# A change to a kernel

A Trainium2 kernel in raw Bass. Each change is traced through the code before it is run; then its result is given, and at the end why.

## The inputs

From the reference program:

~~~python
D_MODEL = 2048
BATCH = 1
SEQ = 256
DEPTH = 2
DEC_BATCH = 8
DEC_SEQ = 4
PAST_LEN = 2048
PAGE_SIZE = 128
EXPAND = 2
D_INNER = EXPAND * D_MODEL
N_AB = (DEPTH + 1) // 2
N_C = DEPTH // 2
CHUNK = 64
EPS = 1e-6
GLA_WIDTH = D_INNER // 2
GLA_HEADS = 4
GLA_DK = GLA_WIDTH // 2 // GLA_HEADS
GLA_DV = GLA_WIDTH // GLA_HEADS
GLA_QK = GLA_HEADS * GLA_DK
GLA_LOWRANK = 16
GLA_GATE_TEMP = 16.0
ML_WIDTH = D_INNER // 2
ML_HEADS = 4
ML_DK = ML_WIDTH // 2 // ML_HEADS
ML_DV = ML_WIDTH // ML_HEADS
ML_QK = ML_HEADS * ML_DK
ML_CONV = 4
AB_SPLITS = (GLA_QK, GLA_QK, GLA_WIDTH, GLA_WIDTH, GLA_LOWRANK,
             ML_QK, ML_QK, ML_WIDTH, ML_WIDTH, ML_WIDTH, ML_HEADS, ML_HEADS)
AB_IN = 2 * GLA_QK + 2 * GLA_WIDTH + GLA_LOWRANK + 2 * ML_QK + 3 * ML_WIDTH + 2 * ML_HEADS
SSD_HEAD_DIM = 64
SSD_HEADS = D_INNER // SSD_HEAD_DIM
SSD_GROUPS = 8
SSD_HPG = SSD_HEADS // SSD_GROUPS
SSD_STATE = 128
SSD_CONV = 4
SSD_CONV_DIM = D_INNER + 2 * SSD_GROUPS * SSD_STATE
~~~

The reference program's inputs, by name, type and shape:

~~~text
x_prompt: float32 [1, 256, 2048]
x_sample: float32 [8, 4, 2048]
state_gla: float32 [1, 8, 4, 256, 512]
state_mlstm_c: float32 [1, 8, 4, 256, 512]
state_mlstm_n: float32 [1, 8, 4, 256]
state_mlstm_m: float32 [1, 8, 4]
state_mlstm_conv: float32 [1, 8, 3, 2048]
state_ssm: float32 [1, 8, 64, 64, 128]
state_ssm_conv: float32 [1, 8, 3, 6144]
norm_ab: float32 [1, 2048]
w_in_ab: float32 [1, 2048, 14360]
gla_w_a2: float32 [1, 16, 1024]
gla_b_a: float32 [1, 1024]
gla_norm: float32 [1, 2048]
mlstm_conv_w: float32 [1, 4, 2048]
mlstm_conv_b: float32 [1, 2048]
mlstm_b_i: float32 [1, 4]
mlstm_b_f: float32 [1, 4]
mlstm_norm: float32 [1, 2048]
w_out_ab: float32 [1, 4096, 2048]
norm_c: float32 [1, 2048]
w_in_c: float32 [1, 2048, 10304]
ssd_conv_w: float32 [1, 4, 6144]
ssd_conv_b: float32 [1, 6144]
ssd_dt_bias: float32 [1, 64]
ssd_a_log: float32 [1, 64]
ssd_d: float32 [1, 64]
ssd_norm: float32 [1, 4096]
w_out_c: float32 [1, 4096, 2048]
final_norm: float32 [2048]
~~~

## The kernel

This version passes the check below. Parts that the changes do not touch are left out, as marked.

~~~python
from contextlib import ExitStack
import concourse.bass as bass
import numpy as np
from concourse import mybir
from concourse.alu_op_type import AluOpType as ALU
F32 = mybir.dt.float32
F32R = mybir.dt.float32r
U32 = mybir.dt.uint32
ACT = mybir.ActivationFunctionType
P = 128
D = 2048
TP, NB, TD = 256, 8, 4
TS = NB * TD
T = TP + TS
S0 = TP
KT = D // P
# ... lines 17 to 26 left out
C_NAB, C_NC, C_FN, C_GN, C_MN, C_BA, C_MCB = 0, 16, 32, 48, 64, 80, 88
# ... lines 28 to 31 left out
class Steps:
    def __init__(self, eng, sem):
        self.eng, self.sem, self.n = eng, sem, 0
    def then_wait(self, ins):
        ins.then_inc(self.sem, 1)
        self.n += 1
        self.eng.wait_ge(self.sem, self.n)
    def restart(self):
        self.eng.sem_clear(self.sem)
        self.n = 0
class Core:
    def __init__(self, nc, ctx):
        self.nc, self.ctx = nc, ctx
        sb, ps = self.sb, self.ps
        self.xn_hi = sb("xn_hi", [P, KT, T], F32R)
        self.xn_lo = sb("xn_lo", [P, KT, T], F32R)
# ... lines 48 to 50 left out
        self.ident = sb("ident", [P, P])
# ... lines 52 to 54 left out
        self.seg = sb("seg", [P, NB])
        self.fold = sb("fold", [P, TS])
        self.keep = sb("keep", [P, T])
        self.parT = sb("parT", [P, 640])
        self.bank = [ps(f"bank{i}", [P, 512]) for i in range(8)]
# ... lines 60 to 66 left out
def load_unit(sp, core, ws, quad, j, src):
    sp.wait_ge(ws["split"], quad * UNITS + (j + 1))
    sp.sem_inc(ws["turns"], 1)
# ... lines 70 to 74 left out
def split_lo_unit(dve, core, ws, quad, j):
    dve.wait_ge(ws["hi"], quad * UNITS + (j + 1))
    dve.tensor_tensor(core.w_lo[:, j], core.w_raw[:, j % RAW], core.w_hi[:, j].bitcast(F32),
                      ALU.subtract).then_inc(ws["split"], 1)
def project_unit(pe, core, ws, quad, j, hi, lo, kt0, banks, first, last):
    pe.wait_ge(ws["split"], quad * UNITS + (j + 1 + RAW))
    for m in range(2):
        for kk in range(UK):
# ... lines 83 to 85 left out
            e = last and j == UNITS - 1 and kk == UK - 1
# ... lines 87 to 96 left out
def rsqrt_act(act, out, var, steps):
    steps.then_wait(act.activation(out, var, ACT.Ln))
    return act.activation(out, out, ACT.Exp, scale=-0.5)
def rsqrt_newton(dve, r, var, tmp, steps):
    steps.then_wait(dve.tensor_tensor(tmp, r, r, ALU.mult))
    steps.then_wait(dve.scalar_tensor_tensor(tmp, tmp, -0.5, var, ALU.mult, ALU.mult))
    return dve.scalar_tensor_tensor(r, tmp, 1.5, r, ALU.add, ALU.mult)
def samples(ap, width=TD):
    return ap.rearrange("p (b t) -> p b t", t=width)
def samples2(ap, width=TD):
    return ap.rearrange("p k (b t) -> p k b t", t=width)
class NormJob:
    def __init__(self, core, sem, tag, xT, wcol, sq, var, r, tmp, y=None):
        self.core, self.xT, self.wcol, self.y = core, xT, wcol, y
# ... lines 111 to 116 stand in the diff
        sp.dma_start(dst[:, 4 * q:4 * q + 4], self.xT[:, 4 * q:4 * q + 4]).then_inc(self.stored[q], 16)
    def scalar_square(self, act, k, wait):
        if k >= 4:
            act.wait_ge(self.sq_free, k - 3)
        act.wait_ge(self.ready, wait)
        act.activation(self.sq[:, k % 4], self.xT[:, k], ACT.Square).then_inc(self.squared, 1)
    def vector_sum(self, dve, k, slot):
        dve.wait_ge(self.squared, k + 1)
        if isinstance(k, int) and k == 0:
            dve.tensor_copy(self.tmp[:], self.sq[:, slot]).then_inc(self.sq_free, 1)
        else:
            dve.wait_ge(self.sq_free, k)
            dve.tensor_tensor(self.tmp[:], self.tmp[:], self.sq[:, slot], ALU.add).then_inc(self.sq_free, 1)
    def tensor_total(self, pe, bank):
        pe.wait_ge(self.sq_free, KT)
        pe.matmul(bank[:, 0:T], self.core.ones[:], self.tmp[:], start=True, stop=True).then_inc(self.total, 1)
    def scalar_r(self, act, steps, then=None):
        act.wait_ge(self.var_ok, 1)
        rsqrt_act(act, self.r[:], self.var[:], steps).then_inc(self.r0, 1)
        if then is not None:
# ... lines 137 to 164 stand in the diff
        dve.tensor_tensor(c.xn_lo[:, k:k + 4], self.xT[:, k:k + 4], c.xn_hi[:, k:k + 4].bitcast(F32), ALU.subtract
                          ).then_inc(self.done, 1)
def gate_product(pe, core, hi, lo, out, normed, done):
    for k in range(KT):
        if k % 4 == 0:
            pe.wait_ge(normed, k // 4 + 1)
        pe.matmul(out, hi[:, k], core.xn_hi[:, k], start=k == 0, stop=False)
        pe.matmul(out, hi[:, k], core.xn_lo[:, k], start=False, stop=False)
        ins = pe.matmul(out, lo[:, k], core.xn_hi[:, k], start=False, stop=k == KT - 1)
    ins.then_inc(done, 1)
def gate_weights(core, ctx):
    return [core.sb("gate_" + n, [P, KT, 96], d, ctx) for n, d in (("w", F32), ("w_hi", F32R), ("w_lo", F32R))]
def setup(nc, core, io, scr, ws, gw):
    with ExitStack() as tmp:
        sb = lambda n, s, d=F32: core.sb(n, s, d, tmp)
        sem = lambda n: nc.alloc_semaphore(name="su_" + n)
        xr = sb("x_rows", [P, 3, D])
        xT = sb("su_xT", [P, KT, T])
        par = sb("par_rows", [P, 5, P])
        dsk = sb("d_skip", [32, 2])
        segw = sb("seg_wide", [P, 4, NB])
        sq, var, r, t1 = sb("su_sq", [P, 4, T]), sb("su_var", [P, T]), sb("su_r", [P, T]), sb("su_t", [P, T])
        x_in = [sem(f"x_in{q}") for q in range(4)]
        p_in, p_in_pool, made, dve_s, act_s, dex, tr, par_t = (
            sem(n) for n in ("par_in", "par_in_pool", "masks", "dve", "act", "d_wide", "x_turned", "par_turned"))
        ppar, msteps, gw_in, gw_hi, gw_lo, prod = (sem(n) for n in "par_pe pool gate_w_in gate_w_hi gate_w_lo product".split())
        norm = NormJob(core, sem, "norm", xT, C_NAB, sq, var, r, t1)
        block = tmp.enter_context(nc.Block())
        rows = lambda ap: ap.rearrange("o (t c) -> (o t) c", c=P)
        plan = [(rows(io["norm_ab"]), 0, 0), (rows(io["norm_c"]), 0, 16),
# ... lines 195 to 201 left out
        def _(sp):
# ... lines 203 to 210 left out
            for q in range(KT // 4):
                norm.store(sp, scr["x0T"], q)
        @block.gpsimd
        def _(pool):
            pool.memset(gw[0][:], 0.0).then_inc(msteps, 1)
            pool.memset(core.ident[:], 0.0)
            pool.memset(core.tri[:], 1.0)
            pool.memset(core.smask[:], 1.0)
            pool.memset(segw[:], 1.0).then_inc(msteps, 1)
            pool.wait_ge(msteps, 2)
            pool.affine_select(out=core.ident[:], in_=core.ident[:], compare_op=ALU.not_equal, fill=1.0,
                               base=0, pattern=[[-1, P]], channel_multiplier=1)
            pool.affine_select(out=core.tri[:], in_=core.tri[:], compare_op=ALU.is_ge, fill=0.0,
                               base=0, pattern=[[1, P]], channel_multiplier=-1)
            sm, sg = samples(core.smask[:]), segw[:]
            pool.affine_select(out=sm, in_=sm, compare_op=ALU.is_ge, fill=0.0, base=96,
                               pattern=[[TD, NB], [1, TD]], channel_multiplier=-1)
            pool.affine_select(out=sg, in_=sg, compare_op=ALU.is_ge, fill=0.0, base=0,
                               pattern=[[-TS, 4], [-TD, NB]], channel_multiplier=1).then_inc(msteps, 1)
            pool.wait_ge(msteps, 3)
            pool.affine_select(out=sm, in_=sm, compare_op=ALU.is_ge, fill=0.0, base=-96,
                               pattern=[[-TD, NB], [0, TD]], channel_multiplier=1)
            pool.affine_select(out=sg, in_=sg, compare_op=ALU.is_ge, fill=0.0, base=TD - 1,
                               pattern=[[TS, 4], [TD, NB]], channel_multiplier=-1).then_inc(made, 1)
            for src, slot, row in plan[6:]:
                pool.dma_start(par[row:row + src.shape[0], slot], src).then_inc(p_in_pool, 16)
# ... lines 237 to 242 stand in the diff
            dve.memset(core.ones[:], 1.0)
            st.then_wait(dve.memset(core.keep[:], 1.0))
            dve.memset(core.keep[:, 0:1], 0.0)
            dve.memset(samples(core.keep[:, S0:T])[:, :, 0:1], 0.0)
            for k in range(KT):
                dve.wait_ge(tr, k + 1)
                dve.tensor_copy(xT[:, k], core.bank[k % 4][:, 0:T]).then_inc(norm.ready, 1)
                if k >= 2:
# ... lines 251 to 275 stand in the diff
        @block.scalar
        def _(act):
            st = Steps(act, act_s)
            for src, slot, row in plan[:6]:
                act.dma_start(par[row:row + src.shape[0], slot], src).then_inc(p_in, 16)
            act.dma_start(dsk[:], io["ssd_d"].rearrange("o (t two) -> (o t) two", two=2)).then_inc(p_in, 16)
            for k in range(KT):
                norm.scalar_square(act, k, k + 1)
            act.wait_ge(gw_in, 48)
            act.activation(gw[1][:], gw[0][:], ACT.Copy).then_inc(gw_hi, 1)
            act.sem_inc(ws["used"], UNITS)
            norm.scalar_r(act, st, lambda: split_hi(act, core, ws, 0))
        @block.tensor
        def _(pe):
            pe.wait_ge(made, 1)
            for k in range(KT):
                if k % 4 == 0:
                    pe.wait_ge(x_in[k // 4], 48)
                if k >= 4:
                    pe.wait_ge(norm.ready, k - 3)
                c = slice(k * P, (k + 1) * P)
                b = core.bank[k % 4]
                pe.transpose(b[:, 0:P], xr[:, 0, c], core.ident[:])
                pe.transpose(b[:, P:2 * P], xr[:, 1, c], core.ident[:])
                pe.transpose(b[:, S0:T], xr[0:TS, 2, c], core.ident[0:TS, 0:TS]).then_inc(tr, 1)
            norm.tensor_total(pe, core.bank[4])
            pe.wait_ge(dex, 1)
            for s, n in ((0, 104), (1, 128), (2, 96), (3, 96), (4, 48)):
                if s >= 2:
                    pe.wait_ge(par_t, s - 1)
                pe.transpose(core.bank[6 + s % 2][:, (s // 2) * P:(s // 2) * P + n], par[0:n, s],
                             core.ident[0:n, 0:n]).then_inc(ppar, 1)
            pe.wait_ge(gw_lo, 1)
            gate_product(pe, core, gw[1], gw[2], core.bank[7][0:96, 0:T], norm.done, prod)
# ... lines 310 to 315 left out
class Gates0:
    def __init__(self, core, sem, io, out, scr, g, ctx, skip, gap):
        self.core, self.io, self.out, self.scr, self.g = core, io, out, scr, g
# ... lines 319 to 323 left out
        self.bif, self.m0, self.dex = sb("ml_bias", [4, 8]), sb("ml_m0", [4, NB]), sb("dec_exp", [4, NB])
# ... lines 325 to 328 left out
        (self.s_in, self.n_in, self.ag_d, self.gps, self.u_d, self.sp_d, self.fu_d, self.fl_d, self.rows_d, self.dx_d, self.tps,
         self.gc_d, self.saved, self.done) = (sem("g0_" + n) for n in (
             "small_in n_in ag gate_psum u softplus f_u f_softplus rows decay turned gcum saved done").split())
# ... lines 332 to 339 left out
    def gpsimd(self, pool):
        out, scr, m = self.out, self.scr, self.m
        pool.wait_ge(self.rows_d, 1)
        pool.dma_start(scr["ml_rows"], self.R[:]).then_inc(self.saved, 16)
        pool.dma_start(out["mm_p"][0].rearrange("b h -> h b"), m[:, TP - 1:TP]).then_inc(self.saved, 16)
        pool.dma_start(out["mm_s"][0].rearrange("b h -> h b"),
                       samples(m[:, S0:T])[:, :, TD - 1]).then_inc(self.saved, 16)
        pool.wait_ge(self.gc_d, 8)
        pool.dma_start(scr["gcum"], self.au[:]).then_inc(self.saved, 16)
        pool.wait_ge(self.saved, 64)
    def scalar(self, act, at, st):
        if at == (0, 0):
            act.wait_ge(self.fu_d, 1)
            st.then_wait(act.activation(self.fa[:], self.fr[:], ACT.Abs))
            st.then_wait(act.activation(self.fa[:], self.fa[:], ACT.Exp, scale=-1.0))
# ... lines 355 to 358 left out
        if at == (1, 0):
            st.then_wait(act.activation(self.au[:], self.au[:], ACT.Exp, scale=-1.0))
            act.wait_ge(self.rows_d, 1)
            act.activation(self.dex[:], self.R[:, R_DEC:R_N], ACT.Exp).then_inc(self.dx_d, 1)
        if at == (1, 1):
            act.activation(self.au[:], self.au[:], ACT.Ln, bias=1.0).then_inc(self.sp_d, 1)
    def tensor(self, pe, at):
        core, B = self.core, self.core.bank
# ... lines 367 to 374 left out
        if at == (0, 3):
            pe.wait_ge(self.n_in, 32)
            pe.wait_ge(self.u_d, 8)
            for t in range(16):
                pe.transpose(B[5][:, 24 * t:24 * t + 24], self.crow[:, t * P:(t + 1) * P], core.ident[0:24, 0:24])
            for t in range(8):
                i = pe.transpose(B[6][:, NB * t:NB * t + NB], self.g["nrow"][:, t * P:(t + 1) * P], core.ident[0:NB, 0:NB])
            i.then_inc(self.tps, 1)
        if at == (1, 3):
            pe.wait_ge(self.dx_d, 1)
            for j in range(3):
                pe.transpose(B[7][:, 4 * j:4 * j + 4], self.apad[:, j * P:(j + 1) * P], core.ident[0:4, 0:4])
            pe.transpose(B[7][0:NB, 16:20], self.dex[:], core.ident[0:4, 0:4]).then_inc(self.tps, 1)
    def vector(self, dve, at, st):
        core, g, B = self.core, self.g, self.core.bank
        ir, fr, fa, fc, a, am, M, m, big = (self.ir, self.fr, self.fa, self.fc, self.a, self.am, self.M, self.m, self.big)
        m0, R, apad, mn, au = self.m0, self.R, self.apad, self.mn, self.au
        if at is None:
            st.then_wait(dve.tensor_scalar(big[:], core.keep[0:4, :], 1.0, 3.0e38, ALU.subtract, ALU.mult))
# ... lines 394 to 398 left out
            dve.tensor_scalar(fr[:], fr[:], self.bif[:, 1:2], None, ALU.add).then_inc(self.fu_d, 1)
# ... lines 400 to 404 left out
        if at == (0, 2):
            dve.wait_ge(self.fu_d, 1)
            dve.wait_ge(self.fl_d, 1)
            st.then_wait(dve.scalar_tensor_tensor(fr[:], fr[:], 0.0, fa[:], ALU.min, ALU.subtract))
            st.then_wait(dve.tensor_tensor_scan(fc[:], core.keep[0:4, :], fr[:], 0.0, ALU.mult, ALU.add))
            dve.memset(apad[:, TP:384], 0.0)
            st.then_wait(dve.tensor_tensor(a[:], ir[:], fc[:], ALU.subtract))
# ... lines 412 to 416 left out
        if at == (0, 3):
            st.then_wait(dve.tensor_tensor_scan(M[:], big[:], am[:], 0.0, ALU.add, ALU.max))
            st.then_wait(dve.tensor_tensor(m[:], fc[:], M[:], ALU.add))
            Ms = samples(M[:, S0:T])
            last = Ms[:, :, TD - 1:TD].broadcast_to([4, NB, TD])
# ... lines 422 to 426 left out
            dve.tensor_tensor(R[:, R_DEC:R_N], m0[:], Ms[:, :, TD - 1], ALU.subtract).then_inc(self.rows_d, 1)
        if at == (1, 3):
            dve.wait_ge(self.sp_d, 1)
            st.then_wait(dve.scalar_tensor_tensor(mn[:], mn[:], 0.0, au[:], ALU.min, ALU.subtract))
        if at in ((2, 0), (2, 1)):
            for t in ((0, 1, 2, 3), (4, 5, 6, 7))[at[1]]:
                dve.tensor_tensor_scan(au[:, t], core.keep[:], mn[:, t], 0.0, ALU.mult, ALU.add).then_inc(self.gc_d, 1)
        if at == (2, 2):
# ... lines 435 to 439 left out
            dve.sem_inc(self.done, 1)
G_QI, G_QR, G_QE, G_KI, G_KF, G_N = 0, T, T + 192, T + 224, T + 608, 2 * T + 608
UPD = 16
def ab_mixers(nc, core, io, out, scr, g, ws):
    with ExitStack() as tmp:
        sb = lambda n, s, d=F32: core.sb(n, s, d, tmp)
        sem = lambda n: nc.alloc_semaphore(name="ab_" + n)
# ... lines 447 to 464 left out
        CP = 3 + TP + NB * 7
        CL = CP - 3
        oT, wide = sb("oT", [P, 4, T]), sb("wide", [P, 2, 4, CP])
# ... lines 468 to 486 left out
        gw = sb("out_dt_w", [P, KT, 64])
        cqf = cq[:].rearrange("p m c -> p (m c)")
        op.place([cqf[:, c:c + 2 * T].rearrange("p (m t) -> p m t", t=T) for c in (0, 2 * T)] + [Ek[:], kf[:]], *bufs[:2])
        rest = OutRest(nc, core, sem, io, out, scr, op, gw, *bufs[2:], None)
# ... lines 491 to 546 left out
        def pool_wait(pool, sm, value):
            pool.wait_ge(sm, value)
            pool.sem_inc(s["pool_w"], 1)
# ... lines 550 to 594 left out
        def _(pool):
            g0.gpsimd(pool)
            load_gates(pool, 0)
            pool_wait(pool, g0.done, 1)
# ... lines 599 to 682 left out
        def t_pv(pe, ml, h, H):
# ... lines 684 to 688 left out
            for f in range(4):
# ... lines 690 to 693 left out
                mm(bk[:, S0:T], state_rows(ml)[:, c], core.fold[:], start=False, stop=True).then_inc(s["o_psum"], 1)
# ... lines 695 to 787 left out
        def a_e0(act, part, h, st):
            if part == "gla":
                act.wait_ge(s["gates_taken"], h + 1)
                st.then_wait(act.activation(Ek[:], DD[:, :, 0:T], ACT.Exp, scale=-1.0 / 16))
                act.activation(DD[:], DD[:], ACT.Exp, scale=1.0 / 16).then_inc(s["e_exp"], 1)
# ... lines 793 to 801 left out
        def a_part(act, slot, ml, h, H, st):
            if slot == 0:
# ... lines 804 to 809 left out
                if ml:
                    act.wait_ge(s["o_ready"], H)
                    act.activation(sq, act_b[:, 4:8], ACT.Tanh, scale=0.5).then_inc(s["tanh_o"], 1)
                if not (isinstance(H, int) and H == 0):
                    act.wait_ge(s["o_ready"], H)
                act.activation(tz, act_b[:, 8:12], ACT.Tanh, scale=0.5).then_inc(s["tanh_z"], 1)
# ... lines 816 to 852 left out
        def _(act):
            st = Steps(act, s["act"])
            act.sem_inc(s["proj_free"], 2)
# ... lines 856 to 901 left out
        def v_gla_factors(dve, h, st):
# ... lines 903 to 905 left out
            prod = lambda c0, n, x: dve.tensor_tensor(DD[:, :, c0:c0 + n], DD[:, :, c0:c0 + n], x, ALU.mult)
# ... lines 907 to 917 left out
        def v_stacks(dve, ml, h, H, st):
            for stack, x, order in ((ks4, kf[:, :, S0:T], (0, 0, 1)), (vs4, act_b[:, (0 if ml else 4):(4 if ml else 8), S0:T], (0, 1, 0))):
# ... lines 920 to 925 left out
                st.then_wait(dve.tensor_tensor(r4[:, :, TS * i:TS * i + TS], x, stack[:, :, 0:TS], ALU.subtract))
# ... lines 927 to 973 left out
        def v_ml_factors(dve, h, st):
# ... lines 975 to 978 left out
            st.then_wait(dve.tensor_tensor(qe[:], qv[:, :, S0:T], mlb[:, R_M0:R_DEC].unsqueeze(1).broadcast_to([P, 2, TS]), ALU.mult))
# ... lines 980 to 991 left out
        def v_part(dve, slot, ml, h, H, st):
            if slot == 0:
# ... lines 994 to 1012 left out
                st.then_wait(dve.tensor_scalar(wn[:], core.parT[:, bass.ds(h * 4 + c0, 4)], 0.5, None, ALU.mult))
            if slot == 1:
# ... lines 1015 to 1018 left out
                dve.tensor_tensor(k3m[:], B[6][0:96, 0:DK].unsqueeze(1).broadcast_to([96, NB, DK]),
                                  core.seg[0:96].unsqueeze(2).broadcast_to([96, NB, DK]), ALU.mult).then_inc(s["k_rows"], 1)
                if ml:
# ... lines 1022 to 1025 left out
                    dve.sem_inc(s["ml_rows_used"], 1)
            if slot == 2 and ml:
# ... lines 1028 to 1033 left out
                dve.scalar_tensor_tensor(oT[:], sq, 1.0, oT[:], ALU.add, ALU.mult).then_inc(s["k_rest"], 1)
            if slot == 3:
                dve.wait_ge(s["o_sq"], H + 1)
                st.then_wait(dve.tensor_tensor(sq[:, 0:2], sq[:, 0:2], sq[:, 2:4], ALU.add))
                dve.tensor_tensor(sq[:, 0], sq[:, 0], sq[:, 1], ALU.add).then_inc(s["sq_sum"], 1)
                dve.wait_ge(s["rms"], H + 1)
                dve.tensor_scalar(var[:], B[6][:, 0:T], 1.0 / DV, EPS, ALU.mult, ALU.add).then_inc(s["var_ok"], 1)
                dve.wait_ge(s["tanh_z"], H + 1)
                dve.scalar_tensor_tensor(tz, tz, 1.0, act_b[:, 8:12], ALU.add, ALU.mult)
                if ml:
# ... lines 1044 to 1047 left out
                    dve.scalar_tensor_tensor(nout, g["nrow"][:, bass.ds(h * DK, DK)], g["dcol"][:, bass.ds(h, 1)],
                                             B[7][0:NB, DK:2 * DK], ALU.mult, ALU.add).then_inc(s["n_done"], 1)
# ... lines 1050 to 1055 left out
        def v_update(dve, H, i0, i1):
            for i in range(i0, i1):
                b, kt = i // 2, i % 2
                dve.wait_ge(s["upd"], H * UPD + (i + 1))
                dve.scalar_tensor_tensor(state[:, b, kt], state[:, b, kt], dec[:, kt, b:b + 1], B[4 + i % 4][:, :],
                                         ALU.mult, ALU.add).then_inc(s["upd_done"], 1)
# ... lines 1062 to 1078 left out
        def _(dve):
            st = Steps(dve, s["dve"])
            dve.sem_inc(s["upd_done"], 4)
            dve.memset(att[:], 0.0)
            st.then_wait(dve.memset(cq[:, :, 0:3], 0.0))
            for ml, h, q0, sml, sh, H in turns(dve):
# ... lines 1085 to 1124 left out
                if ml is not None:
                    dve.sem_inc(s["qk_used"], 1)
                    dve.sem_inc(s["e0"], 1)
                if ml:
                    dve.wait_ge(s["upd_done"], h * UPD + (4 * UPD + 4))
                    st.then_wait(dve.tensor_copy(dec[:], mlb[:, R_DEC:R_N].unsqueeze(1).broadcast_to([P, 2, NB])))
# ... lines 1131 to 1134 left out
class OutProj:
    def __init__(self, core, sem, io, scr, ws, last, par0):
        self.core, self.ws, self.last, self.par0 = core, ws, last, par0
        self.q0 = Q_OUT_C if last else Q_OUT_AB
        self.w = io["w_out_c" if last else "w_out_ab"][0].rearrange("(k p) c -> p k c", p=P)
        self.scr, self.x_src = scr, scr["x1T" if last else "x0T"]
# ... lines 1141 to 1145 left out
        self.pairs = [(core.bank[0], core.bank[1]), (core.bank[2], core.bank[3])]
    def place(self, slots, o2_hi, o2_lo):
        self.slots, self.o2_hi, self.o2_lo = slots, o2_hi, o2_lo
    def load_weights(self, sp, n, j):
        half, og = (n // OG, n % OG) if isinstance(n, int) else (1, n - OG)
        k = KT * half + UK * j
# ... lines 1152 to 1162 left out
    def low_o(self, dve, c):
        hi, lo = self.chunk(c)
        dve.wait_ge(self.o_high, c + 1)
        dve.tensor_tensor(lo, lo.bitcast(F32), hi.bitcast(F32), ALU.subtract).then_inc(self.o_split, 1)
# ... lines 1167 to 1173 left out
    def project(self, pe, n, j):
# ... lines 1175 to 1178 left out
        par = (n + self.par0) % 2 if isinstance(n, int) else None
        project_unit(pe, c, self.ws, n + self.q0, j, hi, lo, 0, self.pairs[par], True, True)
    def add_half(self, dve, og):
# ... lines 1182 to 1184 left out
        for m in range(2):
            ins = dve.tensor_tensor(x[:, m], pair[m][:, 0:T], x[:, m], ALU.add)
        ins.then_inc(self.summed, 1)
class OutRest:
    def __init__(self, nc, core, sem, io, out, scr, op, gw, xT, sq, var, r, t1, rows):
        self.nc, self.core, self.io, self.out, self.scr, self.op, self.gw = nc, core, io, out, scr, op, gw
        self.last, self.q0, self.xT, self.sq = op.last, op.q0 + OG, xT, sq
# ... lines 1192 to 1196 left out
        self.gw_in, self.gw_hi, self.gw_lo, self.prod = (sem("rest_" + n) for n in "gate_w_in gate_w_hi gate_w_lo product".split())
        self.wh, self.wl = (x[:].rearrange("p k t -> p (k t)")[:, 0:KT * 64].rearrange("p (k c) -> p k c", c=64)
                            for x in (op.o2_hi, op.o2_lo))
        self.norm = NormJob(core, sem, "rest_norm", xT, C_FN if self.last else C_NC, sq, var, r, t1, xT if self.last else None)
    def sync(self, sp):
        op, norm, io, out = self.op, self.norm, self.io, self.out
# ... lines 1203 to 1208 left out
        if self.last:
# ... lines 1210 to 1218 left out
                                     ).then_inc(self.saved[n % self.RS], 16)
            for i in range(self.RS):
                sp.wait_ge(self.saved[i], 16 * 12 // self.RS)
        else:
            for q in range(3):
                norm.store(sp, self.scr["x1T"], q)
            wc = io["w_in_c"][0].rearrange("(k p) c -> p k c", p=P)
            for j in range(UNITS):
                load_unit(sp, self.core, op.ws, Q_SSD, j, wc[:, UK * j:UK * j + UK, 4096:4096 + GW])
            norm.store(sp, self.scr["x1T"], 3)
    def gpsimd(self, pool):
        for i in range(4):
            pool.wait_ge(self.op.x_out[i], 32)
        pool.dma_start(self.xT[:], self.scr["xhT"]).then_inc(self.x_in, 16)
# ... lines 1233 to 1238 stand in the diff
            pe.wait_ge(op.summed, OG - 1 + og)
        else:
            pe.wait_ge(self.norm.ready, og * 2 - 2)
        for j in range(UNITS):
            if isinstance(og, int) and og == 0:
                pe.wait_ge(op.o_split, 4 + j + 1)
            project_unit(pe, self.core, op.ws, og + self.q0, j, op.o2_hi, op.o2_lo, 0, op.pairs[(par + op.par0) % 2], True, True)
    def tensor(self, pe):
        core, norm, xT = self.core, self.norm, self.xT
        B = core.bank
        self.t_group(pe, 0, 0)
        self.t_group(pe, 1, 1)
        with pe.Fori(1, OG // 2) as pr:
            self.t_group(pe, pr * 2, 0)
            self.t_group(pe, pr * 2 + 1, 1)
        norm.tensor_total(pe, B[4])
        if self.gw is not None:
            pe.wait_ge(self.gw_lo, 1)
# ... lines 1257 to 1263 stand in the diff
                        pe.wait_ge(self.y_rows[(n - 3) % 2], (n - 3) // 2 + 1)
                    for m in range(4):
                        w_ = P if j < 2 else TS
                        i = pe.transpose(B[5 + n % 3][0:w_, m * P:(m + 1) * P], xT[:, 4 * f + m, j * P:j * P + w_], core.ident[:])
                    i.then_inc(self.turned, 1)
    def rows_out(self, eng, copy, n):
        k = P if n % 3 < 2 else TS
        eng.wait_ge(self.turned, n + 1)
        if n >= self.RS:
            eng.wait_ge(self.saved[n % self.RS], 16 * (n // self.RS))
        copy(self.rows[0:k, n % self.RS], self.core.bank[5 + n % 3][0:k, :]).then_inc(self.y_rows[n % 2], 1)
    def a_squares(self, act, tiles, n):
        norm = self.norm
        for i in range(2):
            if not (isinstance(n, int) and n < 4):
                act.wait_ge(norm.sq_free, n + i - 3)
            act.wait_ge(norm.ready, n + i + 1)
            slot = (n + i) % 4 if isinstance(n, int) else tiles[1] + i
            act.activation(self.sq[:, slot:slot + 1], self.xT[:, bass.ds(n + i, 1)], ACT.Square).then_inc(norm.squared, 1)
    def scalar(self, act):
        core, ws, q0, norm = self.core, self.op.ws, self.q0, self.norm
        st = Steps(act, self.act_s)
# ... lines 1286 to 1288 left out
        with act.Fori(1, OG // 2 - 1) as pr:
            for par in range(2):
                split_hi(act, core, ws, pr * 2 + (q0 + par + 1))
                self.a_squares(act, (None, 2 * par), pr * 4 + 2 * par)
        for og in (OG - 2, OG - 1):
            if not (self.last and og == OG - 1):
                split_hi(act, core, ws, q0 + og + 1)
            self.a_squares(act, None, 2 * og)
        if self.gw is not None:
            act.wait_ge(self.gw_in, 16)
            act.wait_ge(ws["used"], (q0 + OG + 1) * UNITS)
            act.activation(self.wh, self.gw[:], ACT.Copy).then_inc(self.gw_hi, 1)
        norm.scalar_r(act, st)
        if self.last:
            for n in range(1, 12, 2):
                self.rows_out(act, lambda o, i: act.activation(o, i, ACT.Copy), n)
    def v_group(self, dve, og, par):
        op, norm = self.op, self.norm
        dve.wait_ge(op.ws["used"], og * UNITS + (self.q0 + 2) * UNITS)
        for m in range(2):
            x = self.xT[:, bass.ds(og * 2 + m, 1)].rearrange("p o t -> p (o t)")
            dve.tensor_tensor(x, op.pairs[(par + op.par0) % 2][m][:, 0:T], x, ALU.add).then_inc(norm.ready, 1)
    def v_sums(self, dve, n, slot):
        for i in range(2):
            self.norm.vector_sum(dve, n + i, slot + i)
    def vector(self, dve):
        core, ws, q0, norm = self.core, self.op.ws, self.q0, self.norm
        st = Steps(dve, self.dve_s)
        for og in range(2):
            split_lo(dve, core, ws, q0 + og + 1)
            if og == 0:
                dve.wait_ge(self.x_in, 16)
            self.v_group(dve, og, og)
            if og:
                self.v_sums(dve, 0, 0)
        with dve.Fori(1, OG // 2 - 1) as pr:
            for par in range(2):
                split_lo(dve, core, ws, pr * 2 + (q0 + par + 1))
                self.v_group(dve, pr * 2 + par, par)
                self.v_sums(dve, pr * 4 + (2 * par - 2), 2 - 2 * par)
        for og in (OG - 2, OG - 1):
            if not (self.last and og == OG - 1):
                split_lo(dve, core, ws, q0 + og + 1)
            self.v_group(dve, og, og % 2)
            self.v_sums(dve, 2 * og - 2, 2 - 2 * (og % 2))
        self.v_sums(dve, KT - 2, 2)
        if self.gw is not None:
# ... lines 1336 to 1342 stand in the diff
def rest_buffers(core, tag, ctx, last, skip):
    sb = lambda n, s, d=F32: core.sb(f"{tag}_{n}", s, d, ctx)
    o2_hi, o2_lo = sb("o_hi", [P, KT, T], F32R), sb("o_lo", [P, KT, T], F32R)
    if skip:
        sb("skip", [P, skip // 4])
    xT, sq = sb("xT", [P, KT, T]), sb("sq", [P, 4, T])
    var, r, t1 = (sb(n, [P, T]) for n in ("var", "r", "t1"))
    return o2_hi, o2_lo, xT, sq, var, r, t1, (sb("rows", [P, 4, 512]) if last else None)
K_C0, K_C1, K_CS, K_C01, K_D0, K_D1, K_DS, K_W0, K_W1, K_ES, K_N = range(11)
def layer1_buffers(core, ctx):
    return dict(hist=core.sb("ssd_history", [P, CT, 24], F32, ctx), cols=core.sb("ssd_cols", [P, K_N, SSD_H], F32, ctx))
class Gates1:
    def __init__(self, core, sem, io, scr, g, ctx, gap):
        self.core, self.io, self.scr, self.g = core, io, scr, g
        sb = lambda n, s, d=F32: core.sb("g1_" + n, s, d, ctx)
        self.crow, self.par = sb("conv_rows", [24, 6144]), sb("params", [64, 8])
# ... lines 1359 to 1362 left out
        (self.s_in, self.r_in, self.u_d, self.sp_d, self.wx_d, self.wx_e, self.pad_d, self.turned, self.nc_d, self.saved, self.hist,
         self.done) = (sem("g1_" + n) for n in
                       "small_in rows_in u softplus w_arg w_exp pad turned negc saved hist done".split())
    def sync(self, sp):
        io = self.io
        sp.dma_start(self.par[:, 0:1], io["ssd_dt_bias"].rearrange("o h -> h o")).then_inc(self.s_in, 16)
        sp.dma_start(self.par[:, 1:2], io["ssd_a_log"].rearrange("o h -> h o")).then_inc(self.s_in, 16)
        sp.dma_start(self.crow[:], io["state_ssm_conv"][0].rearrange("b t c -> (b t) c")).then_inc(self.r_in, 16)
    def gpsimd(self, pool):
        pool.wait_ge(self.nc_d, 1)
        pool.dma_start(self.scr["negc"], self.au[:]).then_inc(self.saved, 16)
        pool.wait_ge(self.pad_d, 1)
        pool.dma_start(self.scr["we"], self.we[:]).then_inc(self.saved, 16)
        pool.wait_ge(self.saved, 32)
        pool.wait_ge(self.done, 1)
    def scalar(self, act, k, st):
        if k == 0:
            act.wait_ge(self.s_in, 32)
            act.activation(self.par[:, 1:2], self.par[:, 1:2], ACT.Exp)
            act.wait_ge(self.u_d, 1)
            st.then_wait(act.activation(self.au[:], self.dt[:], ACT.Abs))
            st.then_wait(act.activation(self.au[:], self.au[:], ACT.Exp, scale=-1.0))
# ... lines 1385 to 1389 left out
    def tensor(self, pe, k):
        core, B = self.core, self.core.bank
        if k == 3:
            pe.wait_ge(self.r_in, 16)
            for t in range(CT):
                i = pe.transpose(B[5 + t // 16][:, 24 * (t % 16):24 * (t % 16) + 24], self.crow[:, t * P:(t + 1) * P],
                                 core.ident[0:24, 0:24])
            i.then_inc(self.turned, 1)
        if k == 5:
            pe.wait_ge(self.pad_d, 1)
            pe.wait_ge(self.hist, 1)
            for n in range(K_N):
                i = pe.transpose(B[5 + n // 8][:, 64 * (n % 8):64 * (n % 8) + 64], self.pad[:, n * P:(n + 1) * P],
                                 core.ident[0:64, 0:64])
            i.then_inc(self.turned, 1)
    def vector(self, dve, k, st):
        core, g, B = self.core, self.g, self.core.bank
        par, dt, au, c, keep2, wx = self.par, self.dt, self.au, self.c, self.keep2, self.wx
        pad, we, tot = self.pad, self.we, self.tot
        cs = samples(c[:, S0:T])
        if k is None:
            dve.memset(pad[:], 0.0)
            st.then_wait(dve.tensor_copy(keep2[:], core.keep[0:64]))
            dve.memset(keep2[:, P:P + 1], 0.0)
            dve.wait_ge(self.s_in, 32)
            dve.tensor_scalar(dt[:], B[4][0:64, 0:T], par[:, 0:1], None, ALU.add).then_inc(self.u_d, 1)
        if k == 1:
            dve.wait_ge(self.sp_d, 1)
            st.then_wait(dve.scalar_tensor_tensor(dt[:], dt[:], 0.0, au[:], ALU.max, ALU.add))
            st.then_wait(dve.tensor_scalar(c[:], dt[:], par[:, 1:2], None, ALU.mult))
            st.then_wait(dve.tensor_tensor_scan(c[:], keep2[:], c[:], 0.0, ALU.mult, ALU.add))
            dve.tensor_scalar(au[:], c[:], -1.0, None, ALU.mult).then_inc(self.nc_d, 1)
            dve.tensor_scalar(we[:, TS:2 * TS], c[:, S0:T], -1.0, None, ALU.mult)
            st.then_wait(dve.tensor_tensor(tot[:, 0:1], c[:, P - 1:P], c[:, TP - 1:TP], ALU.add))
            dve.tensor_scalar(wx[:, 0:P], c[:, 0:P], tot[:, 0:1], None, ALU.subtract)
            dve.tensor_scalar(wx[:, P:TP], c[:, P:TP], c[:, TP - 1:TP], None, ALU.subtract)
            dve.tensor_tensor(samples(wx[:, S0:T]), cs, cs[:, :, TD - 1:TD].broadcast_to([64, NB, TD]), ALU.subtract
                              ).then_inc(self.wx_d, 1)
        if k == 2:
            dve.tensor_copy(pad[:, 0:TP], c[:, 0:TP])
            dve.tensor_copy(pad[:, K_CS * P + 96:K_CS * P + P], c[:, S0:T])
            dve.tensor_scalar(pad[:, K_C01 * P:K_C01 * P + P], c[:, 0:P], c[:, P - 1:P], None, ALU.subtract)
            dve.tensor_copy(pad[:, K_D0 * P:K_D0 * P + TP], dt[:, 0:TP])
            dve.tensor_copy(pad[:, K_DS * P + 96:K_DS * P + P], dt[:, S0:T])
        if k == 3:
            dve.wait_ge(self.wx_e, 1)
            dve.tensor_tensor(pad[:, K_W0 * P:K_W0 * P + TP], wx[:, 0:TP], dt[:, 0:TP], ALU.mult)
            dve.tensor_copy(pad[:, K_ES * P:K_ES * P + P].rearrange("p (g t) -> p g t", g=4),
                            we[:, TS:2 * TS].unsqueeze(1).broadcast_to([64, 4, TS]))
            dve.tensor_tensor(we[:, 0:TS], wx[:, S0:T], dt[:, S0:T], ALU.mult).then_inc(self.pad_d, 1)
        if k == 4:
            dve.wait_ge(self.turned, 1)
            for i in range(3):
                ins = dve.tensor_copy(g["hist"][:, 16 * i:16 * i + 16].rearrange("p t c -> p (t c)"), B[5 + i][:, 0:384])
            ins.then_inc(self.hist, 1)
        if k == 6:
            dve.wait_ge(self.turned, 2)
            dve.tensor_copy(g["cols"][:, 0:8].rearrange("p n h -> p (n h)"), B[5][:, :])
            dve.tensor_copy(g["cols"][:, 8:K_N].rearrange("p n h -> p (n h)"), B[6][:, 0:64 * (K_N - 8)]).then_inc(self.done, 1)
def ssd_mixer(nc, core, io, out, scr, g, ws):
    with ExitStack() as tmp:
        sb = lambda n, s, d=F32: core.sb("ssd_" + n, s, d, tmp)
        sem = lambda n: nc.alloc_semaphore(name="ssd_" + n)
        CP = 3 + TP + NB * 7
# ... lines 1454 to 1484 left out
        full = [sem(f"bank{4 + i}_full") for i in range(4)]
        free = [sem(f"bank{4 + i}_free") for i in range(4)]
# ... lines 1487 to 1494 left out
        rest = OutRest(nc, core, sem, io, out, scr, op, None, *bufs[2:], rows)
# ... lines 1496 to 1513 left out
        def wait_free(eng, job, G):
            b, n = at(job, G)
            if not (isinstance(n, int) and n == 0):
                eng.wait_ge(free[b], n)
        def wait_read(eng, job, G):
            b, n = at(job, G)
            eng.wait_ge(free[b], n + 1)
        def wait_full(eng, job, G):
            b, n = at(job, G)
            eng.wait_ge(full[b], n + 1)
# ... lines 1524 to 1532 left out
        def load_group(sp, gg):
            for i in range(SL):
                if isinstance(gg, int) and gg == 0 and i == 0:
                    continue
                for j in range(UNITS):
                    k = slice(UK * j, UK * j + UK)
                    quad = gg * SL + (Q_SSD + i)
                    if i == 2:
                        srcs = [wv[:, k, bass.ds(gg * P + (8192 + 1024 * t), P)] for t in range(2)]
                        sp.wait_ge(ws["split"], quad * UNITS + (j + 1))
                        sp.sem_inc(ws["turns"], 1)
# ... lines 1544 to 1576 left out
        def pool_wait(pool, sm, value):
            pool.wait_ge(sm, value)
            pool.sem_inc(s["pool_w"], 1)
# ... lines 1580 to 1662 left out
        def t_brow(pe, G):
# ... lines 1664 to 1667 left out
            pe.transpose(bk[0:96, 256:384], bstack[:], core.ident[:]).then_inc(full_, 1)
# ... lines 1669 to 1724 left out
        def t_rms(pe, G):
            bk, full_ = fill("rms")
            wait_free(pe, "rms", G)
            pe.wait_ge(s["squared"], G * 4 + 4)
# ... lines 1729 to 1807 left out
        def a_step(act, k, G, st):
# ... lines 1809 to 1833 left out
            if k == 7:
                act.wait_ge(s["args"], G * 4 + 4)
                act.wait_ge(s["proj_free"], G * SL + SL)
                act.activation(zt, z[:], ACT.Tanh, scale=0.5).then_inc(s["tanh_z"], 1)
            if k == 13:
# ... lines 1839 to 1842 left out
                act.sem_inc(free[0], 1)
            if 13 <= k <= 16:
                q = k - 13
                act.wait_ge(s["gated"], G * 4 + (q + 1))
                act.activation(sq[:, q], y[:, q], ACT.Square, scale=0.5).then_inc(s["squared"], 1)
# ... lines 1848 to 1898 left out
        def v_prep(dve, k, gg, st):
# ... lines 1900 to 1914 left out
            if 12 <= k <= 15:
# ... lines 1916 to 1924 left out
                else:
                    ins.then_inc(s["conv"], 1)
                    dve.wait_ge(s["conv"], gg + 1)
                    dve.sem_inc(s["conv_in_used"], 1)
            if k == 17:
# ... lines 1930 to 1949 left out
                dve.tensor_tensor(bh[:, TS:2 * TS], b_, bstack[:, 0:TS], ALU.subtract).then_inc(s["stacks"], 1)
# ... lines 1951 to 1969 left out
        def v_update(dve, i, G, st):
# ... lines 1971 to 1975 left out
            dve.tensor_tensor(S, S, bk[:].rearrange("p (b n) -> p b n", n=P), ALU.add).then_inc(s["upd"], 1)
            dve.wait_ge(s["upd"], G * 8 + (i + 1))
            dve.sem_inc(free[at(f"u{i}", 0)[0]], 1)
# ... lines 1979 to 1986 left out
        def v_step(dve, k, G, st):
            if k == 0:
# ... lines 1989 to 1991 left out
                st.then_wait(dve.tensor_copy(dd[:], core.parT[:, bass.ds(G * 4 + C_D, 4)]))
                v_x(dve, 0, G)
                v_x(dve, 1, G)
            if k == 1:
# ... lines 1996 to 2002 left out
                dve.tensor_tensor(xsr[96:128].rearrange("p (h c) -> p h c", c=64), xsr[96:128].rearrange("p (h c) -> p h c", c=64),
                                  cc[96:128, K_DS].unsqueeze(2).broadcast_to([32, 8, 64]), ALU.mult).then_inc(s["xsd"], 1)
            if k == 2:
                dve.wait_ge(s["brow"], G + 1)
                bk = wait_full(dve, "brow", G)
                dve.tensor_tensor(b3m[:], bk[0:96, 256:384].unsqueeze(1).broadcast_to([96, NB, P]),
                                  core.seg[0:96].unsqueeze(2).broadcast_to([96, NB, P]), ALU.mult).then_inc(free[at("brow", 0)[0]], 1)
# ... lines 2010 to 2018 left out
            if k == 9:
                dve.wait_ge(s["tanh_z"], G + 1)
                st.then_wait(dve.scalar_tensor_tensor(zt, zt, 1.0, z[:], ALU.add, ALU.mult))
                dve.sem_inc(s["zg"], 1)
            if k == 11:
                bk = wait_full(dve, "inter", G)
                dve.tensor_tensor(irows.rearrange("p (h c) -> p h c", c=64), bk[:].rearrange("p (h c) -> p h c", c=64),
                                  cc[:, K_ES].unsqueeze(2).broadcast_to([P, 8, 64]), ALU.mult).then_inc(free[0], 1)
                wait_read(dve, "inter", G)
                dve.sem_inc(s["we_used"], 1)
# ... lines 2029 to 2032 left out
            if k == 18:
                bk = wait_full(dve, "rms", G)
                dve.tensor_scalar(var[:], bk[:, 0:T], 1.0 / 512, EPS, ALU.mult, ALU.add).then_inc(free[0], 1)
# ... lines 2036 to 2058 left out
        def _(dve):
# ... lines 2060 to 2062 left out
            dve.sem_inc(s["conv_in_used"], 1)
            for gg, G in turns(dve):
# ... lines 2065 to 2070 left out
                for i in range(SL):
                    for j in range(UNITS):
# ... lines 2073 to 2076 left out
                        if G is None:
                            g1.vector(dve, 4 * i + j, st)
                            if 4 * i + j == 6:
                                dve.wait_ge(g1.done, 1)
# ... lines 2081 to 2086 left out
def program(nc, io, out):
    with ExitStack() as ctx:
        ctx.enter_context(nc.allow_non_contiguous_dma(reason="a few columns of gates"))
        core = Core(nc, ctx)
        scr = {n: nc.dram_tensor(f"scr_{n}", s, F32).ap() for n, s in
# ... lines 2092 to 2094 left out
        with ExitStack() as layer:
            g = layer0_buffers(core, layer)
            with ExitStack() as early:
                gw = gate_weights(core, early)
# ... lines 2099 to 2115 left out
def kernel(**inputs):
# ... lines 2117 to 2120 left out
    for name in _INS:
        a = np.ascontiguousarray(inputs[name])
        arrays[f"in_{name}"] = a
        io[name] = nc.dram_tensor(f"in_{name}", a.shape, mybir.dt.from_np(a.dtype), kind="ExternalInput").ap()
# ... lines 2125 to 2128 left out
~~~

## The check

Each version is built for the chip and then run in the instruction-level simulator with its race detector on. The run must end, and the outputs must be finite and agree with the reference within bounds. A version can fail by a data race, a semaphore race, a deadlock, NaN or inf, wrong values, a read of memory that it has not written, or a refusal by the build. The simulator fills memory that was never written with NaN and refuses most reads of bytes that still belong to an earlier tile. The race detector takes semaphore waits and drains, with what follows from them, as order. Queue order serves between TensorE's matmuls and transposes, except in the row-tile case below; on another engine it does not order a compute instruction's write after an earlier compute instruction's read, whatever the distance. It also counts as data races, when nothing orders them, two engines on one PSUM bank and 32-partition quadrant, reads included; two matmuls from different row tiles of one tiling mode into one bank and quadrant; and two Pool instructions in which different Q7 cores both read or both write the same 16 partitions, the cores being counted from each operand's start partition. A wait on an engine's compute instruction covers its earlier compute instructions. Most reads of SBUF or PSUM bytes last written under another tensor's name are refused, padding included.

## Change 1, to the kernel above

~~~diff
--- before.py
+++ after.py
@@ -111,6 +111,7 @@
         self.sq, self.var, self.r, self.tmp = sq, var, r, tmp
         self.ready, self.squared, self.scaled, self.high, self.var_ok, self.r0, self.done, self.sq_free, self.total = (
             sem(f"{tag}_{n}") for n in "x_ready squared scaled high variance r_first normed sq_free total".split())
+        self.root, self.weighted, self.pool_scaled = sem(f"{tag}_root"), sem(f"{tag}_weighted"), sem(f"{tag}_pool_scaled")
         self.stored = [sem(f"{tag}_x_stored{q}") for q in range(KT // 4)]
     def store(self, sp, dst, q):
         sp.wait_ge(self.ready, 4 * q + 4)
@@ -137,28 +138,44 @@
             then()
         if self.y is None:
             for i in range(0, KT, 4):
-                act.wait_ge(self.scaled, i // 4 + 1)
+                act.wait_ge(self.pool_scaled if i % 8 else self.scaled, i // 8 + 1)
                 act.activation(self.core.xn_hi[:, i:i + 4], self.xT[:, i:i + 4], ACT.Copy).then_inc(self.high, 1)
-    def vector(self, dve, bank, steps):
+    def scale(self, eng, g, sem):
+        c = self.core
+        if self.y is None:
+            eng.wait_ge(self.stored[g], 16)
+        for k in range(4 * g, 4 * g + 4):
+            w = c.parT[:, self.wcol + k:self.wcol + k + 1]
+            x = self.xT[:, k]
+            ins = eng.scalar_tensor_tensor(x, x, w, self.r[:], ALU.mult, ALU.mult)
+        ins.then_inc(sem, 1)
+    def vector(self, dve, bank, steps, between=None):
         dve.wait_ge(self.total, 1)
         dve.tensor_scalar(self.var[:], bank[:, 0:T], 1.0 / D, EPS, ALU.mult, ALU.add).then_inc(self.var_ok, 1)
+        if between is not None:
+            between()
         dve.wait_ge(self.r0, 1)
         steps.then_wait(rsqrt_newton(dve, self.r[:], self.var[:], self.tmp[:], steps))
-        c = self.core
-        for k in range(KT):
-            if self.y is None and k % 4 == 0:
-                dve.wait_ge(self.stored[k // 4], 16)
-            w = c.parT[:, self.wcol + k:self.wcol + k + 1]
-            x = self.xT[:, k]
-            ins = dve.scalar_tensor_tensor(x, x, w, self.r[:], ALU.mult, ALU.mult)
-            if self.y is not None:
-                ins.then_inc(self.done, 1)
-            elif k % 4 == 3:
-                ins.then_inc(self.scaled, 1)
-            if self.y is None and k % 4 == 3 and k > 3:
-                self.rest(dve, k - 7)
+        dve.sem_inc(self.root, 1)
+        self.scale(dve, 0, self.scaled)
+        self.scale(dve, 2, self.scaled)
         if self.y is None:
-            self.rest(dve, KT - 4)
+            for g in range(4):
+                self.rest(dve, 4 * g)
+    def gpsimd(self, pool):
+        wide = lambda ap: ap.unsqueeze(2).broadcast_to([P, 4, T])
+        for g in (1, 3):
+            pool.wait_ge(self.ready, 4 * g + 4)
+            if self.y is None:
+                pool.wait_ge(self.stored[g], 16)
+            x = self.xT[:, 4 * g:4 * g + 4]
+            w = self.core.parT[:, self.wcol + 4 * g:self.wcol + 4 * g + 4]
+            pool.tensor_tensor(x, x, wide(w), ALU.mult).then_inc(self.weighted, 1)
+        pool.wait_ge(self.root, 1)
+        pool.wait_ge(self.weighted, 2)
+        for g in (1, 3):
+            x = self.xT[:, 4 * g:4 * g + 4]
+            pool.tensor_tensor(x, x, self.r[:].unsqueeze(1).broadcast_to([P, 4, T]), ALU.mult).then_inc(self.pool_scaled, 1)
     def rest(self, dve, k):
         c = self.core
         dve.wait_ge(self.high, k // 4 + 1)
@@ -237,6 +254,8 @@
             wv = io["w_in_ab"][0].rearrange("(k p) c -> p k c", p=P)
             for c, src, n in ((0, 6144, 16), (32, 14352, 4), (64, 14356, 4)):
                 pool.dma_start(gw[0][:, :, c:c + n], wv[:, :, src:src + n]).then_inc(gw_in, 16)
+            pool.wait_ge(par_t, 5)
+            norm.gpsimd(pool)
         @block.vector
         def _(dve):
             st = Steps(dve, dve_s)
@@ -251,25 +270,26 @@
                     norm.vector_sum(dve, k - 2, (k - 2) % 4)
             norm.vector_sum(dve, KT - 2, 2)
             norm.vector_sum(dve, KT - 1, 3)
-            dve.wait_ge(p_in, 16 * 7)
-            dve.wait_ge(p_in_pool, 16 * (len(plan) - 6))
-            dve.tensor_copy(par[96:128, 1].rearrange("p (two c) -> p two c", two=2),
-                            dsk[:].unsqueeze(2).broadcast_to([32, 2, 64])).then_inc(dex, 1)
-            dve.wait_ge(made, 1)
-            for q in range(1, 4):
-                st.then_wait(dve.tensor_tensor(segw[:, 0], segw[:, 0], segw[:, q], ALU.add))
-            dve.tensor_copy(core.seg[:], segw[:, 0])
-            st.then_wait(dve.tensor_copy(core.fold[:], core.ident[:, 0:TS]))
-            for q in range(1, 4):
-                st.then_wait(dve.tensor_tensor(core.fold[:], core.fold[:], core.ident[:, TS * q:TS * q + TS], ALU.add))
-            for s, n in ((0, 104), (1, 128), (2, 96), (3, 96), (4, 48)):
-                dve.wait_ge(ppar, s + 1)
-                dve.tensor_copy(core.parT[:, s * P:s * P + n], core.bank[6 + s % 2][:, (s // 2) * P:(s // 2) * P + n]
-                                ).then_inc(par_t, 1)
-            dve.wait_ge(par_t, 5)
-            dve.wait_ge(gw_hi, 1)
-            dve.tensor_tensor(gw[2][:], gw[0][:], gw[1][:].bitcast(F32), ALU.subtract).then_inc(gw_lo, 1)
-            norm.vector(dve, core.bank[4], st)
+            def masks_and_parameters():
+                dve.wait_ge(p_in, 16 * 7)
+                dve.wait_ge(p_in_pool, 16 * (len(plan) - 6))
+                dve.tensor_copy(par[96:128, 1].rearrange("p (two c) -> p two c", two=2),
+                                dsk[:].unsqueeze(2).broadcast_to([32, 2, 64])).then_inc(dex, 1)
+                dve.wait_ge(made, 1)
+                for q in range(1, 4):
+                    st.then_wait(dve.tensor_tensor(segw[:, 0], segw[:, 0], segw[:, q], ALU.add))
+                dve.tensor_copy(core.seg[:], segw[:, 0])
+                st.then_wait(dve.tensor_copy(core.fold[:], core.ident[:, 0:TS]))
+                for q in range(1, 4):
+                    st.then_wait(dve.tensor_tensor(core.fold[:], core.fold[:], core.ident[:, TS * q:TS * q + TS], ALU.add))
+                for s, n in ((0, 104), (1, 128), (2, 96), (3, 96), (4, 48)):
+                    dve.wait_ge(ppar, s + 1)
+                    dve.tensor_copy(core.parT[:, s * P:s * P + n], core.bank[6 + s % 2][:, (s // 2) * P:(s // 2) * P + n]
+                                    ).then_inc(par_t, 1)
+                dve.wait_ge(par_t, 5)
+                dve.wait_ge(gw_hi, 1)
+                dve.tensor_tensor(gw[2][:], gw[0][:], gw[1][:].bitcast(F32), ALU.subtract).then_inc(gw_lo, 1)
+            norm.vector(dve, core.bank[4], st, masks_and_parameters)
             dve.sem_inc(ws["split"], RAW)
             split_lo(dve, core, ws, 0)
             dve.wait_ge(norm.done, KT // 4)
@@ -1233,6 +1253,7 @@
         if self.gw is not None:
             pool.dma_start(self.gw[:], self.io["w_in_c"][0].rearrange("(k p) c -> p k c", p=P)[:, :, 10240:10304]).then_inc(self.gw_in, 16)
             pool.wait_ge(self.gw_in, 16)
+        self.norm.gpsimd(pool)
     def t_group(self, pe, og, par):
         op = self.op
         if isinstance(og, int) and og < 2:
@@ -1257,7 +1278,7 @@
             gate_product(pe, core, self.wh, self.wl, B[4][0:64, 0:T], norm.done, self.prod)
         if self.last:
             for f in range(4):
-                pe.wait_ge(norm.done, 4 * f + 4)
+                pe.wait_ge(norm.pool_scaled if f % 2 else norm.scaled, f // 2 + 1)
                 for j in range(3):
                     n = 3 * f + j
                     if n >= 3:
@@ -1336,7 +1357,10 @@
             dve.wait_ge(self.gw_hi, 1)
             dve.tensor_tensor(self.wl, self.gw[:], self.wh.bitcast(F32), ALU.subtract).then_inc(self.gw_lo, 1)
         norm.vector(dve, core.bank[4], st)
-        dve.wait_ge(norm.done, KT if self.last else KT // 4)
+        if self.last:
+            dve.wait_ge(norm.scaled, 2)
+        else:
+            dve.wait_ge(norm.done, KT // 4)
         if self.last:
             for n in range(0, 12, 2):
                 self.rows_out(dve, dve.tensor_copy, n)
~~~

### Trace

1. Hunks in order.
- NormJob.__init__ adds semaphores `root`, `weighted` and `pool_scaled`.
- NormJob: ACT's `xn_hi` loop now waits on `scaled` or `pool_scaled` alternately. A new `scale` serves DVE groups 0 and 2 of `xT`. `vector` gains `between`. A new `gpsimd` has Pool multiply groups 1 and 3 of `xT` in place, first by `parT` columns, later by `r`.
- Setup, Pool: `wait_ge(par_t, 5)`, then `norm.gpsimd`.
- Setup, DVE: mask, parameter and gate work moves into `masks_and_parameters`, run between `var_ok` and `r0`.
- OutRest.gpsimd: `self.norm.gpsimd(pool)` at its end.
- OutRest.tensor, last layer: waits on `scaled`/`pool_scaled` replace `done`.
- OutRest.vector, last layer: waits on `scaled` 2 instead of `done` 16.

2. Do the counts of the `xn_hi` loop meet? i=0 waits scaled 1; i=4 waits pool_scaled 1; i=8 waits scaled 2; i=12 waits pool_scaled 2. DVE increments `scaled` after group 0 and after group 2; Pool increments `pool_scaled` after groups 1 and 3. Each `high` increment follows, and `rest` for k=0, 4, 8, 12 waits high 1 to 4, giving `done` 4. The map matches groups to their producers.

3. Can the moved setup block deadlock? DVE waits `total`, writes `var`, increments `var_ok`, then runs the block. PE runs `norm.tensor_total(pe, core.bank[4])` before `pe.wait_ge(dex, 1)`, so `total` does not need `dex`. The block waits `gw_hi`, which ACT issues before `scalar_r`, and `made`, incremented by Pool early. The parameter DMAs from Pool come before its new `par_t` wait. PE's parameter transposes need `dex`, which the block gives, then `par_t` 1 to 3, which it also gives. No cycle appears.

4. In setup, does Pool overwrite `xT` while ACT's Square still reads it? ACT runs `act.activation(self.sq[:, k % 4], self.xT[:, k], ACT.Square)`. Pool's writes follow `pool.wait_ge(par_t, 5)`. The `par_t` increments now sit on DVE after `dve.wait_ge(self.total, 1)`; `total` follows `sq_free` 16, and the last `vector_sum` waits `squared` 16. So all sixteen squares are complete before Pool's first write. The DMA that stores group 1 is covered by `pool.wait_ge(self.stored[g], 16)`. `parT` is fully written by par_t 5 too. That `par_t` wait lies outside `NormJob.gpsimd`, so the same question has to be asked again for OutRest.

5. Is `r` ready and are the operands legal? `steps.then_wait(rsqrt_newton(...))` precedes `dve.sem_inc(self.root, 1)`, so Pool's reading after `root` 1 sees a completed `r`. The second Pool pass waits `weighted` 2, so the in-place chain is ordered. All operands are fp32 in SBUF, shape [128, 4, 288], with zero-step broadcasts; Pool touches no PSUM. Each core works on its own partitions, the same for inputs and output.

6. OutRest.gpsimd, in order: waits on `x_out`; `pool.dma_start(self.xT[:], self.scr["xhT"]).then_inc(self.x_in, 16)`; the gate load and its wait when `gw` exists; then `norm.gpsimd`. DVE waits `x_in` 16 before `v_group(0)`, so every update of `xT` comes after that DMA. Nothing between it and `norm.gpsimd` waits on any norm progress. The only guards left are those inside: for g=1, `pool.wait_ge(self.ready, 8)`, and for layer 0 also `stored[1]` 16.

7. What do those guards cover? `ready` is incremented by DVE in `v_group`, once per tile: og=3, m=1 gives 8. So DVE's adds into tiles 4 to 7 are complete. `stored[1]` belongs to SP: `sp.wait_ge(self.ready, 4 * q + 4)` and then the DMA. In the printed store no wait on `squared` or `sq_free` occurs. Lines 1203 to 1208 of `sync` are left out.

8. Who else reads tiles 4 to 7 then? ACT in `a_squares`: `act.wait_ge(norm.ready, n + i + 1)` and Square of `self.xT[:, bass.ds(n + i, 1)]`. For n=6, i=1 (pr=1, par=1 gives 4+2=6) it waits `ready` 8, exactly the count that releases Pool. ACT's Square of tile 7 and Pool's `x = x * w` over tiles 4 to 7 therefore start from the same DVE increment. Could `ready` imply the earlier squares? DVE's `v_sums` trails: at pr=1, par=1 it sums from n=4-0=4, after `v_group(3)` has issued its `ready`. Tile 7 is not covered in any case, since its Square itself needs the same `ready` 8.

9. Could the `stored[1]` wait supply the order in layer 0? Of another engine's compute, a DMA completion shows only what the issuing SP had waited on. To cover the Square of tile 7, SP would have to wait on that Square, or on something that follows it, before issuing store 1. The printed `load_unit` waits of Q_SSD, which follow ACT's `split_hi`, come after `for q in range(3): norm.store(...)`, so they do not stand before store 1. The unseen lines might hold weight loads with `split` waits; whether they pass such a point before store 1 is not shown.

10. Test g=3, where those waits do come first. `split_hi(act, core, ws, q0 + og + 1)` for og=7 is issued before `a_squares(act, None, 14)`. Even the last Q_SSD unit's `split` covers ACT only up to squares 12 and 13. Store 3 waits `ready` 16. The Squares of tiles 14 and 15 come after that `split_hi`; tile 15's also waits `ready` 16. Any SP wait on the weight units up to Q_SSD thus leaves tiles 14 and 15 uncovered, and Pool's group 3 write of tiles 12 to 15 has no order with them. This holds whatever the unseen weight loads do.

11. The last layer has no `stored` wait: `if self.y is None` skips it. Pool's group 1 write there is guarded by `ready` 8 alone, against the Square of tile 7. That one is bare and, in time, likely to overlap: ACT could square a weighted value, giving a wrong variance too.

12. The remaining places. Final PE waits: f=0 scaled 1, f=1 pool_scaled 1, f=2 scaled 2, f=3 pool_scaled 2; these match. DVE waiting `scaled` 2 then copies from PSUM after `turned`, so it needs no more. DVE's groups 0 and 2 are written after `total`, which implies all squares.

13. Weighing: setup is sound because `par_t` 5 stands after `total`. OutRest lost that order: Pool's write of `xT` groups 1 and 3 waits `ready` and a store, never `squared` or `total`, while ACT's Square reads the same bytes. The first meeting is in layer 0's OutRest, a write after a read across engines, unordered on every schedule. Wrong values are only a possible consequence, ranked behind. The forecast is a data race on `xT` between Pool and ACT.

Verdict before the run: it fails with a data race (chance of passing: 4 in 100).

### Result

The version failed with a data race.

~~~text
RaceCondition: Single-core race (core 0)
WRITE(oa_xT) without proper synchronization with prior op READ(oa_xT) which is Activation instruction #620, but this WRITE is only synchronized with Activation instructions through #619.
Prior Instruction I-8174 : ACT Activation wait:S[ab_rest_norm_x_ready]>=15 out=[dt.float32@oa_sq_set+576:[[1152, 128], [1, 288]]] in=[dt.float32@oa_xT_set+4032:[[4608, 128], [1, 288]], 0, 1, 0] func=ActivationFunctionType.Square  update:S[ab_rest_norm_squared]++1
Current Instruction I-1991 :  PL TensorTensor wait:S[ab_rest_norm_x_stored3]>=16 out=[dt.float32@oa_xT_set+3456:[[4608, 128], [1, 1152]]] in=[dt.float32@oa_xT_set+3456:[[4608, 128], [1, 1152]], dt.float32@parT_set+28:[[640, 128], [1, 4], [0, 288]]] op=AluOpType.mult  update:S[ab_rest_norm_weighted]++1
~~~

## Trying a fix

Step 10 found it: Square #620 reads tile 14 (`oa_xT_set+4032`, slot 2), while Pool's group 3 multiply writes tiles 12 to 15 (`+3456`), ordered only through #619. `NormJob.gpsimd` must wait for `squared` 4g+4, which covers both groups in both OutRest layers.

~~~diff
--- before.py
+++ after.py
@@ -166,5 +166,5 @@
         wide = lambda ap: ap.unsqueeze(2).broadcast_to([P, 4, T])
         for g in (1, 3):
-            pool.wait_ge(self.ready, 4 * g + 4)
+            pool.wait_ge(self.squared, 4 * g + 4)
             if self.y is None:
                 pool.wait_ge(self.stored[g], 16)
~~~

ACT increments `squared` once per tile, in order, so counts 8 and 16 cover all Squares through tiles 7 and 15. Each such Square waited for `ready` of its tile, so DVE's adds stay ordered before Pool's write. No Square needs Pool's multiply, so no cycle should appear. The remaining risk is a second fault in the split scaling, such as a left-out user of `done` in the last layer; the printed counts match, which outweighs it. Chance of passing: 88 in 100.

The patched version passed the check.

The run confirms that waiting on `squared` 8 and 16 closes the race in both OutRest layers, and that the counts meet; the patched version was not run on a chip. This cures the fault. Pool still weights groups 1 and 3 before `root`. It gives up only an overlap of Pool's write with Squares still to come in or before its group. The same line serves setup, which `par_t` 5 already ordered.

## Why change 1 failed

The rule is from the check: a write after another engine's read needs a path through semaphores. Before the change every scaling write stood on DVE after `dve.wait_ge(self.total, 1)`, which follows all sixteen squares. In setup the `par_t` wait keeps that order.

A chip is exposed too: the Trainium skill's architecture overview says that engines run in parallel and synchronize only through semaphores. The last layer lacks even the store's delay, so Square could read weighted values there.

The trace in hindsight. The forecast was right. Step 10 decided it: it showed that tiles 14 and 15 stay uncovered whatever the left-out weight loads do.

Step 9 rested on left-out lines 1203 to 1208 and left layer 0's group 1 open. Pool issues g=1 before g=3, yet the message reports g=3, so group 1 was likely ordered there by unseen waits. Step 13's "groups 1 and 3" is therefore shown in layer 0 only for group 3.

The failing run did not reach the last-layer fault of step 11. The patched version does not have it, since the same `squared` wait serves both layers.

To carry over. When in-place scaling moves to another engine, check that its new wait covers every earlier reader of those bytes, and not only their writer: here `ready` released both the Square and the overwrite, while the order through `total` was left behind on the vector engine.
